# A change to a kernel

A Trainium2 kernel in raw Bass. Each change is traced through the code before it is run; then its result is given, and at the end why.

## The inputs

From the reference program:

~~~python
D_MODEL = 1024
BATCH = 1
SEQ = 1024
DEPTH = 1
CONV_WIDTH = D_MODEL // 2
RWKV_WIDTH = D_MODEL - CONV_WIDTH
RWKV_HEAD = 64
RWKV_HEADS = RWKV_WIDTH // RWKV_HEAD
CONV_K = 31
DECAY_LORA = 64
A_LORA = 64
GATE_LORA = 160
D_FF = 2816
FFN_CONV_K = 3
N_RWKV_IN = 3 * RWKV_WIDTH + DECAY_LORA + A_LORA + GATE_LORA
N_IN = 2 * CONV_WIDTH + N_RWKV_IN
RWKV_SPLITS = (RWKV_WIDTH, 2 * RWKV_WIDTH, 3 * RWKV_WIDTH,
               3 * RWKV_WIDTH + DECAY_LORA, 3 * RWKV_WIDTH + DECAY_LORA + A_LORA)
RMS_EPS = 1e-6
LN_EPS = 1e-5
LNX_EPS = 64e-5
DEPTH_2 = 2
HEAD_DIM = 64
ATTN_WIDTH = D_MODEL
N_Q_HEADS = ATTN_WIDTH // HEAD_DIM
N_KV_HEADS = N_Q_HEADS // 4
Q_PER_KV = N_Q_HEADS // N_KV_HEADS
KV_WIDTH = N_KV_HEADS * HEAD_DIM
WINDOW = 128
ATTN_BLOCK = 128
D_INNER = D_MODEL
SSM_HEAD_DIM = 64
N_SSM_HEADS = D_INNER // SSM_HEAD_DIM
N_SSM_GROUPS = 2
SSM_HEADS_PER_GROUP = N_SSM_HEADS // N_SSM_GROUPS
D_STATE = 128
CONV_WIDTH_2 = 4
CHUNK = 128
RMS_EPS_2 = 1e-5
def setup_inputs(seed=0):
    out = dict(first_inputs(seed))
    for name, value in second_inputs(seed + 1).items():
        if name != "x":
            out[name + "_2"] = value
    return out
def setup_inputs(seed=0):
    import zlib
    import numpy as np
    out = dict(_drawn_inputs(seed))
    spreads = {}
    factors = {'mix_post_g': 3.131,
     'conv_dw_b': 6.601,
     'conv_ln_g': 3.947,
     'conv_ln_b': 8.0,
     'w2': 4.409,
     'k_k': 4.347,
     'k_a': 3.777,
     'lnx_g': 5.781,
     'lnx_b': 8.0,
     'ffn_pre_g': 2.762,
     'ffn_post_g': 3.897,
     'ffn_dw_b': 6.919,
     'conv_b_2': 5.768,
     'd_skip_2': 2.752,
     'ssm_norm_w_2': 8.0,
     'sinks_2': 5.386}
    for name, (base, spread) in spreads.items():
        noise = np.random.default_rng([zlib.crc32(name.encode()), seed]).standard_normal(out[name].shape)
        drawn = base * np.exp(spread * noise) if base else spread * noise
        out[name] = __import__('jax').numpy.asarray(drawn.astype(out[name].dtype))
    for name, factor in factors.items():
        out[name] = (out[name] * factor).astype(out[name].dtype)
    return out
~~~

## The kernel

This version passes the check below. Parts that the changes do not touch are left out, as marked.

~~~python
from collections import namedtuple
from contextlib import ExitStack
import numpy as np
import concourse.bass as bass
from concourse import mybir
F32 = mybir.dt.float32
F32R = mybir.dt.float32r
ACT = mybir.ActivationFunctionType
ALU = mybir.AluOpType
AX = mybir.AxisListType.X
P = 128
T = 1024
D = 1024
TT = T // P
KT = D // P
NH = T // 2
CW = 512
CT = CW // P
CONV_K = 31
CPAD = CONV_K - 1
HD = 64
RH = CW // HD
LORA = 64
GLORA = 160
# ... lines 25 to 27 left out
FT = D_FF // P
# ... lines 29 to 32 left out
KVW = KVH * HD
DI = 1024
SH = DI // HD
# ... lines 36 to 47 left out
COLS = {}
# ... lines 49 to 85 left out
def alloc(m, ctx, name, shape, dtype=F32):
    m.tensors += 1
    return ctx.enter_context(m.nc.sbuf_tensor(f"{name}_sb{m.tensors}", shape, dtype))
def on_the_right(m, ctx, name, shape):
    m.tensors += 1
    return ctx.enter_context(m.nc.sbuf_tensor(f"{name}_sb{m.tensors}", shape, F32, side="right"))
# ... lines 92 to 94 left out
        self.ctx = ExitStack()
        self.tensors = 0
        self.phases = 0
        self.used = []
# ... lines 99 to 101 left out
    m.PS = m.ctx.enter_context(nc.psum_tensor("PS", [P, 8, 512], F32))
# ... lines 103 to 108 left out
    m.HT = None
    m.col = lambda name, k=0, n=1: m.cols[:, COLS[name][0] + k:COLS[name][0] + k + n]
    m.const = lambda name: m.consts[:, CONSTS[name][0]:CONSTS[name][0] + CONSTS[name][1]]
# ... lines 112 to 114 left out
        self.eng, self.sem, self.n = eng, sem, 0
# ... lines 116 to 119 left out
def phase(m, names):
    m.phases += 1
    handles = [m.nc.alloc_semaphore(f"{n}_{m.phases}") for n in names.split()]
    m.used += handles
    return namedtuple("Signals", names)(*handles)
def recycle(m):
    m.nc.clear_and_free_semaphores(m.used)
    m.used = []
# ... lines 128 to 133 left out
    def load(self, sp, k):
        at = 3 * D * self.sub
        sp.dma_start(self.slots[k], self.m.t.ada_w[k * P:(k + 1) * P, at:at + 2 * D]).then_inc(self.k_in[k], 16)
# ... lines 137 to 159 left out
        m.nc.vector.tensor_tensor(by_group(both), turned, by_group(m.col("ada_b", 2 * KT * i, 2 * KT)), ALU.add
                                  ).then_inc(s.biased, 1)
# ... lines 162 to 166 left out
def bank2(m, b, rows=P):
    return m.PS[0:rows, 2 * b:2 * b + 2, :].rearrange("p a b -> p (a b)")
class NormedIn:
    signals = "in0 in1 in2 in3 in4 in5 in6 in7 sq eps rooted rstd normed turned high free low low_dve"
    ada_signals = " par_in ident_in const_in silu " + AdaRows.signals
    def __init__(self, m, src, norm, HH, HL, X, ev, ada_room=None):
        self.m, self.src, self.norm, self.HH, self.HL = m, src, norm, HH, HL
        self.X, self.ev = X, ev.rearrange("p (a b) -> p a b", a=2)
        self.s = s = phase(m, self.signals + (self.ada_signals if ada_room else ""))
        self.x_in = [s.in0, s.in1, s.in2, s.in3, s.in4, s.in5, s.in6, s.in7]
        self.ada = AdaRows(m, s, norm, ada_room[:-1], KT - 1, ada_room[-1]) if ada_room else None
        self.rstd, self.eps = m.small[:, TT:2 * TT], m.small[:, 2 * TT:2 * TT + 1]
# ... lines 179 to 184 left out
    def sync(self, sp, first_weights=None):
# ... lines 186 to 223 left out
    def scalar(self, act):
# ... lines 225 to 230 left out
        for k in range(TT):
# ... lines 232 to 236 left out
            nc.scalar.activation(self.rstd[:, k:k + 1], self.sums[:, k:k + 1], ACT.Sqrt, scale=1.0 / D,
                                 bias=self.eps).then_inc(s.rooted, 1)
# ... lines 239 to 241 left out
        for n in range(2 * KT):
            scale, shift = self.scale_shift(n)
# ... lines 244 to 246 left out
    def vector(self, dve):
# ... lines 248 to 257 left out
        for n in range(2 * KT):
            scale, shift = self.scale_shift(n)
# ... lines 260 to 268 left out
    def gpsimd(self, pool, steps):
        s = self.s
        for n in steps:
# ... lines 272 to 274 left out
            self.m.nc.gpsimd.tensor_tensor(self.HL[self.at(n)], self.ev[:, n % 2], self.HH[self.at(n)],
                                           ALU.subtract).then_inc(s.low, 1)
def half_product(m, pe, WH, WL, HH, HL, bank, half, ready=None):
    for k in range(KT):
        if ready:
            ready(pe, half, k)
        for a, b in ((WH, HH), (WH, HL), (WL, HH)):
# ... lines 282 to 288 stand in the diff
        WH = alloc(m, ctx, "w_high", [P, 2, KT, P], F32R)
# ... lines 290 to 299 stand in the diff
        jobs += others
        N = len(jobs)
        column = {"u": 0, "gate": CW, "rkv": 2 * CW, "lora": 5 * CW}
        width = lambda job: GLORA - P if job == ("lora", 2) else P
        rows = width
        gates = [j for j in jobs if j[0] == "gate"]
        us = [j for j in jobs if j[0] == "u"]
        shifts = [j for j in jobs if j[0] in ("rkv", "lora")]
        pair = lambda n: n % 4
        rkv = lambda i: V[:, i - 2 * CT] if i >= 2 * CT else RKQ[:, i]
        def free(eng, n):
# ... lines 311 to 315 left out
            else:
                eng.wait_ge(s.shifted, shifts.index(job) + 1)
        @block.sync
        def _(sp):
            def load(n):
                at, w = column[jobs[n][0]] + jobs[n][1] * P, width(jobs[n])
                sp.dma_start(RAW[:, n % 2, :, 0:w], t.w_in[:, at:at + w].rearrange("(k p) n -> p k n", p=P)
                             ).then_inc(raw_in[n % 2], 16)
            h.sync(sp, load)
# ... lines 325 to 330 stand in the diff
                if n == 1:
                    h.gpsimd(pool, range(2 * KT))
                pool.wait_ge(raw_in[n % 2], 16 * (n // 2 + 1))
                if n >= 2:
                    pool.wait_ge(s.tile, n - 1)
                nc.gpsimd.tensor_copy(WH[:, n % 2], RAW[:, n % 2]).then_inc(s.whigh, 1)
                pool.wait_ge(s.whigh, n + 1)
                nc.gpsimd.tensor_tensor(WL[:, n % 2], RAW[:, n % 2], WH[:, n % 2], ALU.subtract).then_inc(s.split, 1)
        @block.tensor
        def _(pe):
            h.tensor(pe, 0)
            for n in range(N):
# ... lines 343 to 345 left out
                for half in range(2):
# ... lines 347 to 349 left out
                    last = half_product(m, pe, WH[:, n % 2], WL[:, n % 2], HH, HL, 2 * pair(n) + half, half,
# ... lines 351 to 353 left out
        def _(act):
            h.scalar(act)
            act.wait_ge(s.om, 1)
            for n, (kind, i) in enumerate(jobs):
# ... lines 358 to 363 stand in the diff
                    nc.scalar.activation(rkv(i), bank2(m, pair(n)), ACT.Identity, scale=om[:, i:i + 1]
                                         ).then_inc(s.part, 1)
                else:
# ... lines 367 to 376 stand in the diff
            h.vector(dve)
            v.tensor_scalar(om[:], m.col("mu", 0, 15), -1.0, 1.0, ALU.mult, ALU.add).then_inc(s.om, 1)
            v.memset(U[:, :, 0:CPAD], 0.0).then_inc(s.pad, 1)
            dve.wait_ge(s.pad, 1)
            taps = []
            def tap():
                q, k = taps.pop(0)
                out, u = MIX[:, q], U[:, q % 2, k:k + T]
# ... lines 385 to 391 left out
            for n, (kind, i) in enumerate(jobs):
# ... lines 393 to 401 left out
                elif kind in ("rkv", "lora"):
                    at = i if kind == "rkv" else 12 + i
                    r = rows((kind, i))
                    dst = rkv(i)[:, 1:T] if kind == "rkv" else LO[0:r, i, 1:T]
                    dve.wait_ge(s.part, shifts.index((kind, i)) + 1)
                    v.scalar_tensor_tensor(out=dst, in0=bank2(m, pair(n), r)[:, 0:T - 1],
                                           scalar=m.col("mu", at)[0:r], in1=dst, op0=ALU.mult, op1=ALU.add
                                           ).then_inc(s.shifted, 1)
                for _ in range(min(8, len(taps))):
# ... lines 411 to 435 stand in the diff
        Q = lambda q: RKQ[:, 2 * CT + q]
        eps = m.small[:, 0:1]
        both = m.small[:, 32:32 + 2 * KT]
# ... lines 439 to 560 stand in the diff
                                     m.const("ident")[rows(g), rows(g)], start=True, stop=True)
            last.then_inc(s.rkt, 1)
            ada(14)
            ada(15)
            pe.wait_ge(s.gmul, 1)
            pe.wait_ge(s.bonus, 1)
            for g in range(4):
                last = pe.matmul(PS[:, g, :], m.const("headpick")[rows(g), 0:P], GROW[rows(g)], start=True, stop=True)
# ... lines 569 to 718 stand in the diff
            dve.wait_ge(s.rows_in, 128)
            dve.wait_ge(s.a_used, 2 * KT)
# ... lines 721 to 727 stand in the diff
        BR = alloc(m, ctx, "b_products", [P, 2, RH, 2, CH])
        GR = alloc(m, ctx, "k_products", [P, 2, RH, 2, CH])
        N2 = alloc(m, ctx, "n_parts", [P, 2, 2 * RH * CH])
# ... lines 731 to 743 left out
        LNX = LO[:, 0].rearrange("p (a c) -> p a c", a=2)
# ... lines 745 to 753 left out
        steps = [("PB", 2, "dve", 1.2), ("N", 2, "dve", 0.6), ("TRa", 2, "act", 1.8), ("SQ1a", 1, "dve", 1.0),
# ... lines 755 to 763 left out
        for k in range(TT + 2):
            at, g, used = k * whole / 2, k % 2, {b: -1 for b in range(4)}
# ... lines 766 to 782 left out
        count, filled, emptied, before, last_in, done = {"act": 0, "dve": 0}, {}, {}, {}, {}, 0
        for k, g, name, eng, banks in plan:
# ... lines 785 to 962 left out
            def square(k):
                empty(act, (k, k % 2, "Y"))
                nc.scalar.activation(Y2k(k), Yk(k), ACT.Square).then_inc(s.squared, 1)
# ... lines 966 to 1018 left out
        def _(pool):
            def gain(k):
                y, rows = Yk(k), lambda i: LNX[:, i].rearrange("p (q c) -> p q c", q=CT)
# ... lines 1022 to 1030 left out
            for k in range(TT):
# ... lines 1032 to 1035 left out
                nc.gpsimd.tensor_tensor(
                    VBk(k).rearrange("p f (a c) -> p f a c", a=2),
                    tok[:, g, 0].rearrange("p (f a c) -> p f a c", f=CT, a=2),
                    bonus[:, k * RH:(k + 1) * RH].rearrange("p (f a) -> p f a", a=2).unsqueeze(3).to_broadcast(
# ... lines 1040 to 1045 stand in the diff
        def _(dve):
            do = Chain(dve, s.chain)
            v = nc.vector
            v.memset(m.small[:, 0:1], LNX_EPS).then_inc(s.eps, 1)
# ... lines 1050 to 1053 left out
            wide = lambda ap: ap.unsqueeze(3).to_broadcast([P, CT, 2, HD])
# ... lines 1055 to 1116 left out
            for part in (y_variance, y_normed, y_gated):
                part(TT - 1)
def out_projection(m, tiles, w, GM, X, dst):
    nc, t, PS = m.nc, m.t, m.PS
    with ExitStack() as ctx:
        WH = alloc(m, ctx, "wo_high", [P, KT, D], F32R)
        WL = alloc(m, ctx, "wo_low", [P, KT, D], F32R)
        RAW = alloc(m, ctx, "wo_raw", [P, 2, D])
        TH = alloc(m, ctx, "mix_high", [P, KT, NH], F32R)
# ... lines 1126 to 1132 stand in the diff
        G = TT // 2
        passes = ((TH, WH), (TH, WL), (TL, WH))
        @block.sync
        def _(sp):
# ... lines 1137 to 1143 stand in the diff
                sp.dma_start(dst[k * P:(k + 1) * P], X[:, k]).then_inc(s.stored, 16)
            sp.wait_ge(s.stored, 16 * TT)
        @block.tensor
        def _(pe):
# ... lines 1148 to 1165 left out
            for k in range(G, TT):
                pe.wait_ge(s.ps_free, k - G + 1)
                for q in range(KT):
                    if k == G:
                        pe.wait_ge(s.low, KT + q + 1)
                    for half in range(2):
                        last = product(k, q, half)
                last.then_inc(s.prod, 1)
        @block.scalar
        def _(act):
            def part(n):
# ... lines 1177 to 1182 stand in the diff
                nc.scalar.copy(WH[:, q], RAW[:, q % 2]).then_inc(s.whigh, 1)
                part(q)
            act.wait_ge(s.eps, 1)
            for q in range(KT):
                part(KT + q)
            for k in range(TT):
                act.wait_ge(s.prod, k + 1)
                nc.scalar.activation(junk[:], bank2(m, k % G), ACT.Square, accum_out=ss[:, k:k + 1]
                                     ).then_inc(s.squared, 1)
# ... lines 1192 to 1219 left out
def up_projection(m, MID, HH, HL, h):
    nc, t, PS = m.nc, m.t, m.PS
    with ExitStack() as ctx:
        RAW = alloc(m, ctx, "up_raw", [P, 2, KT, P])
# ... lines 1224 to 1227 left out
        raw_in = [s.raw0, s.raw1]
        block = ctx.enter_context(nc.Block())
        col = lambda name, at: m.cols[:, bass.ds(at + COLS[name][0], 1)]
# ... lines 1231 to 1308 left out
def down_projection(m, MID, GM, src, dst, ahead):
    nc, t, PS = m.nc, m.t, m.PS
    SLOTS, LAST = 5, 4
# ... lines 1312 to 1315 left out
        RAW = alloc(m, ctx, "down_raw", [P, 2, NH])
# ... lines 1317 to 1321 left out
        raw_in = [s.raw0, s.raw1]
        block = ctx.enter_context(nc.Block())
        ss, base, rstd, eps = (m.small[:, 2 * i * TT:2 * (i + 1) * TT] for i in range(4))
        eps = eps[:, 0:1]
        steps = [(half, q) for half in range(2) for q in range(FT)]
# ... lines 1327 to 1437 left out
        self.src = w[:, at:at + P].rearrange("(k p) n -> p k n", p=P)
        self.ahead_in = m.nc.alloc_semaphore(f"ahead_in_{layer}")
    def load(self, sp):
        sp.dma_start(self.raw, self.src).then_inc(self.ahead_in, 16)
class TurnedIn:
    def __init__(self, m, HH, HL):
        self.m, self.HH, self.HL = m, HH, HL
# ... lines 1445 to 1472 left out
        self.rows = alloc(m, ctx, "dt_rows", [P, 2, SH])
# ... lines 1474 to 1529 left out
def projections_and_attention(m, layer, w, sinks, HH, HL, x, step, attn_d, xbc_d, gate_d, primed):
    nc, t, PS = m.nc, m.t, m.PS
    G4 = 4
    with ExitStack() as ctx:
        KH = alloc(m, ctx, "k", [P, 4, T])
        V = alloc(m, ctx, "v", [P, TT, KVW])
        RAW = alloc(m, ctx, "w_raw", [P, 3, KT, P])
# ... lines 1537 to 1550 left out
        raw_in, stage, bias_in = [s.raw0, s.raw1, s.raw2], [s.stage0, s.stage1], [s.bias0, s.bias1]
        block = ctx.enter_context(nc.Block())
        units = [(g, nb) for g in range(KVH) for nb in range(TT)]
        N = len(units)
        lo = lambda nb: P if nb == 0 else 0
        first = [("k", 0), ("k", 1), ("v", 0), ("v", 1), ("dt", 0), ("q", 0), ("q", 1), ("za", 0), ("za", 1)]
# ... lines 1557 to 1562 left out
        jobs = first + beside
# ... lines 1564 to 1568 left out
        before = {job: sum(o[0] in ("xbc", "zs") for o in staged[:j] if slot[o] == slot[job])
                  for j, job in enumerate(staged)}
# ... lines 1571 to 1577 left out
        pair = lambda n: 2 + n % 2
# ... lines 1579 to 1762 left out
            def exps(u):
                g, nb = units[u]
                act.wait_ge(s.neg, u + 1)
                nc.scalar.activation(ES[:, u % 2], ES[:, u % 2], ACT.Exp).then_inc(s.exps, 1)
                for i in range(G4):
                    p = SC[:, u % 2, i, lo(nb):2 * P]
                    nc.scalar.activation(p, p, ACT.Exp, bias=NM[:, u % 2, i:i + 1],
                                         accum_out=DN[:, u % 2, i:i + 1]).then_inc(s.exps, 1)
# ... lines 1771 to 1873 left out
    nc, t, PS, HT = m.nc, m.t, m.PS, m.HT
# ... lines 1875 to 1877 left out
        SQ = alloc(m, ctx, "gated_squares", [P, KT, P])
# ... lines 1879 to 1890 left out
        eps = m.small[:, 0:1]
# ... lines 1892 to 1901 left out
        count, filled, emptied, before, last_in = {"act": 0, "dve": 0}, {}, {}, {}, {}
# ... lines 1903 to 1912 left out
        wide = lambda ap, c: ap[:, c * SH:(c + 1) * SH].unsqueeze(2).to_broadcast([P, SH, HD])
# ... lines 1914 to 2072 left out
def mix_and_norm(m, layer, w, ln_g, ln_b, attn_d, src, dst, ahead):
    nc, t, PS, HT = m.nc, m.t, m.PS, m.HT
    Q = 2 * KT
    SLOTS, BACK, LAST = 4, 8, 5
    with ExitStack() as ctx:
# ... lines 2078 to 2080 left out
        RAW = alloc(m, ctx, "w_raw", [P, 2, NH])
# ... lines 2082 to 2086 left out
        a_in, raw_in = [s.a_in0, s.a_in1], [s.raw0, s.raw1]
        block = ctx.enter_context(nc.Block())
        sums = m.small[:, 0:2 * TT].rearrange("p (a b) -> p a b", a=2)
        minus_mean, rstd, squares, eps = (m.small[:, i * TT:(i + 1) * TT] for i in range(2, 6))
        eps = eps[:, 0:1]
        X = HT
        tiles = list(range(KT, Q)) + list(range(KT))
# ... lines 2094 to 2183 left out
        def _(dve):
# ... lines 2185 to 2200 left out
            def centre(k):
                dve.wait_ge(s.added, TT + k + 1)
                v.tensor_scalar(minus_mean[:, k:k + 1], sums[:, 0, k:k + 1], sums[:, 1, k:k + 1], -1.0 / D, ALU.add,
                                ALU.mult).then_inc(s.centre, 1)
# ... lines 2205 to 2223 left out
def first_block(m, gate, x_mid, dst, ahead):
    nc, t = m.nc, m.t
    with ExitStack() as whole:
        GM = [gate, on_the_right(m, whole, "gate", [P, D])[:]]
        with ExitStack() as mixing:
# ... lines 2229 to 2234 stand in the diff
                    HH = alloc(m, parts, "h_high", [P, KT, T], F32R)
                    with ExitStack() as early:
                        ADA = alloc(m, early, "ada_rows", [P, KT, T])
                    HL = alloc(m, parts, "h_low", [P, KT, T], F32R)
# ... lines 2239 to 2253 stand in the diff
            MID = alloc(m, ctx, "mid", [P, FT, T])
            with ExitStack() as parts:
                HH, HL = (alloc(m, parts, n, [P, KT, T], F32R) for n in ("h_high", "h_low"))
                up_projection(m, MID, HH, HL, NormedIn(m, x_mid, 1, HH, HL, MID[:, 0:TT], MID[:, TT]))
            down_projection(m, MID, GM[1], x_mid, dst, ahead)
def second_layer(m, i, src, dst, primed, after):
# ... lines 2260 to 2263 left out
    with ExitStack() as whole:
        DT, DA, NA, EI, DE, CD = (alloc(m, whole, n, [P, TT * SH]) for n in ("dt", "dta", "na", "ei", "de", "cd"))
        with ExitStack() as ctx:
            HH, HL = (alloc(m, ctx, n, [P, KT, T], F32R) for n in ("x_high", "x_low"))
# ... lines 2268 to 2280 left out
    m.HT = alloc(m, m.ctx, "HT_2", [P, KT, T])
# ... lines 2282 to 2286 left out
def laid_out(inputs):
# ... lines 2288 to 2293 left out
    ada = a["ada_b"][0].reshape(6, D)
# ... lines 2295 to 2335 left out
~~~

## The check

Each version is built for the chip and then run in the instruction-level simulator with its race detector on. The run must end, and the outputs must be finite and agree with the reference within bounds. A version can fail by a data race, a semaphore race, a deadlock, NaN or inf, wrong values, a read of memory that it has not written, or a refusal by the build. The simulator fills memory that was never written with NaN and refuses most reads of bytes that still belong to an earlier tile.

## Change 1, to the kernel above

~~~diff
--- before.py
+++ after.py
@@ -282,7 +282,7 @@
             last = pe.matmul(m.PS[:, bank, :], a[:, k], b[:, k, half * NH:(half + 1) * NH],
                              start=k == 0 and a is WH and b is HH, stop=k == KT - 1 and a is WL)
     return last
-def in_projection(m, MIX, RKQ, V, LO, HH, HL, h):
+def in_projection(m, MIX, RKQ, V, LO, WA, G2, HH, HL, h):
     nc, t, PS = m.nc, m.t, m.PS
     with ExitStack() as ctx:
         RAW = alloc(m, ctx, "w_raw", [P, 2, KT, P])
@@ -290,10 +290,10 @@
         WL = alloc(m, ctx, "w_low", [P, 2, KT, P], F32R)
         om = alloc(m, ctx, "one_minus_mu", [P, 15])
         U = RKQ[:, 2 * CT:3 * CT].rearrange("p (a b) t -> p a (b t)", a=2)[:, :, 0:CPAD + T]
-        s = phase(m, "raw0 raw1 whigh split tile om pad sig gated part shifted conv")
+        s = phase(m, "raw0 raw1 small_in whigh split tile om pad sig gated part shifted conv")
         raw_in = [s.raw0, s.raw1]
         block = ctx.enter_context(nc.Block())
-        jobs, others = [], [("rkv", i) for i in range(3 * CT)] + [("lora", i) for i in range(3)]
+        jobs, others = [], [("lora", i) for i in range(3)] + [("rkv", i) for i in range(3 * CT)]
         for q in range(CT):
             jobs += [("gate", q), ("u", q)] + others[:3]
             others = others[3:]
@@ -325,6 +325,12 @@
             for n in range(2, N):
                 sp.wait_ge(s.split, n - 1)
                 load(n)
+                if n == 4:
+                    sp.dma_start(WA[0:LORA], t.w2).then_inc(s.small_in, 16)
+                    sp.dma_start(WA[LORA:P], t.a2).then_inc(s.small_in, 16)
+                    sp.dma_start(G2[:, 0], t.g2[0:P]).then_inc(s.small_in, 16)
+                    sp.dma_start(G2[0:GLORA - P, 1], t.g2[P:GLORA]).then_inc(s.small_in, 16)
+            sp.wait_ge(s.small_in, 64)
         @block.gpsimd
         def _(pool):
             for n in range(N):
@@ -358,6 +364,11 @@
                 if kind == "u":
                     continue
                 act.wait_ge(s.tile, n + 1)
+                if n == 10:
+                    for j in range(3):
+                        r = (LORA, P, GLORA - P)[j]
+                        act.wait_ge(s.shifted, shifts.index(("lora", j)) + 1)
+                        nc.scalar.activation(LO[0:r, j], LO[0:r, j], ACT.Sigmoid if j else ACT.Tanh)
                 if kind == "gate":
                     nc.scalar.activation(MIX[:, i], bank2(m, pair(n)), ACT.Sigmoid).then_inc(s.sig, 1)
                 elif kind == "rkv":
@@ -367,10 +378,6 @@
                     r = rows((kind, i))
                     nc.scalar.activation(LO[0:r, i], bank2(m, pair(n), r), ACT.Identity,
                                          scale=om[0:r, 12 + i:13 + i]).then_inc(s.part, 1)
-            for i in range(3):
-                r = (LORA, P, GLORA - P)[i]
-                act.wait_ge(s.shifted, len(shifts) - 2 + i)
-                nc.scalar.activation(LO[0:r, i], LO[0:r, i], ACT.Sigmoid if i else ACT.Tanh)
         @block.vector
         def _(dve):
             v = nc.vector
@@ -411,25 +418,24 @@
                     tap()
             while taps:
                 tap()
-def mixing_operands(m, MIX, RKQ, LO, GM, G2, A, CS, PC, bonus):
+def mixing_operands(m, MIX, RKQ, LO, WA, GM, G2, A, CS, PC, bonus, LB):
     nc, t, PS = m.nc, m.t, m.PS
     QW = 2 * P
+    SLOTS = 3
     with ExitStack() as ctx:
-        WA = alloc(m, ctx, "lora_w", [P, CW])
-        SQ = alloc(m, ctx, "squares", [P, T])
-        RKP = alloc(m, ctx, "rk_products", [P, T])
+        SQ = alloc(m, ctx, "squares", [P, 2, T])
         EX = alloc(m, ctx, "exps", [P, 2, 2, T])
-        LB = alloc(m, ctx, "ln_wide", [P, T])
         LM, KN, BO = (alloc(m, ctx, n, [P, QW]) for n in ("ln_stat", "key_norm", "bonus_rows"))
         om = alloc(m, ctx, "one_minus_ka", [P, CT])
         rk_sel = alloc(m, ctx, "rk_select", [P, CT, 32])
-        SLOT = alloc(m, ctx, "ada_slots", [P, 2, 2 * D])
-        AROW, GROW = SQ[:, 0:512], SQ[:, 512:T]
+        SLOT = alloc(m, ctx, "ada_slots", [P, SLOTS, 2 * D])
+        RKP = SQ[:, 1]
+        AROW, GROW = GM[1][:, 0:512], GM[1][:, 512:D]
         GB, GG = GM[0][:, 0:512], GM[0][:, 512:D]
-        s = phase(m, "w_in g_in rows_in a_in0 a_in1 a_used sq ss kroot kfloor kinv knb kkn lns lnm lnb lnc centred lnq lnss "
-                     "lnroot lnr scaled z sig eps sel ka kmod rk scan ex ex_used rks rkc rkt bonus acopy aturn abias "
+        s = phase(m, "rows_in a_in0 a_in1 a_in2 a_used sq ss kroot kfloor kinv knb kkn lns lnm lnb lnc centred lnq lnss "
+                     "lnroot lnr z sig eps sel ka kmod rk scan ex rks rkc rkt bonus acopy aturn abias "
                      "kq signed ex_done gadd gmul gb")
-        a_in = [s.a_in0, s.a_in1]
+        a_in = [s.a_in0, s.a_in1, s.a_in2]
         block = ctx.enter_context(nc.Block())
         R = lambda q: RKQ[:, q]
         K = lambda q: RKQ[:, CT + q]
@@ -439,122 +445,128 @@
         rows = lambda g: slice(32 * g, 32 * g + 32)
         part = lambda g: slice(QW * g, QW * (g + 1))
         pair = lambda n: PS[:, 2 * n:2 * n + 2, :].rearrange("p a b -> p (a b)")
-        wide = PS[:, 6:8, :]
+        wide = lambda n: PS[:, 2 * n:2 * n + 2, :]
         as_wide = lambda ap: ap.rearrange("p (a b) -> p a b", a=2)
         @block.sync
         def _(sp):
             def load(j):
                 k = j % KT
                 if j < KT:
-                    src, dst = t.ada_w[k * P:(k + 1) * P, 3 * D:5 * D], SLOT[:, j % 2]
+                    src, dst = t.ada_w[k * P:(k + 1) * P, 3 * D:5 * D], SLOT[:, j % SLOTS]
                 else:
                     src = t.ada_w[k * P:(k + 1) * P].rearrange("p (a n) -> p a n", n=D)[:, 2:6:3]
-                    dst = SLOT[:, j % 2].rearrange("p (a n) -> p a n", a=2)
-                sp.dma_start(dst, src).then_inc(a_in[j % 2], 16)
-            load(0)
-            sp.dma_start(WA[0:LORA], t.w2).then_inc(s.w_in, 16)
-            sp.dma_start(WA[LORA:P], t.a2).then_inc(s.w_in, 16)
-            load(1)
-            for g in range(4):
-                i, n = g // 2, (g % 2) * 512
-                at = (2 + 3 * i) * D + n
-                gain = (t.mix_post_g, t.ffn_post_g)[i]
-                sp.dma_start(GB[rows(g)], t.ada_b[:, at:at + 512].to_broadcast([32, 512])).then_inc(s.rows_in, 16)
-                sp.dma_start(GG[rows(g)], gain[:, n:n + 512].to_broadcast([32, 512])).then_inc(s.rows_in, 16)
-            sp.dma_start(G2[:, 0], t.g2[0:P]).then_inc(s.g_in, 16)
-            sp.dma_start(G2[0:GLORA - P, 1], t.g2[P:GLORA]).then_inc(s.g_in, 16)
-            for j in range(2, 2 * KT):
-                sp.wait_ge(s.a_used, j - 1)
+                    dst = SLOT[:, j % SLOTS].rearrange("p (a n) -> p a n", a=2)
+                sp.dma_start(dst, src).then_inc(a_in[j % SLOTS], 16)
+            for j in range(SLOTS):
                 load(j)
-            sp.wait_ge(s.g_in, 32)
+            for j in range(SLOTS, 2 * KT):
+                sp.wait_ge(s.a_used, j - SLOTS + 1)
+                load(j)
+                if j < SLOTS + 4:
+                    g = j - SLOTS
+                    i, n = g // 2, (g % 2) * 512
+                    at = (2 + 3 * i) * D + n
+                    gain = (t.mix_post_g, t.ffn_post_g)[i]
+                    sp.dma_start(GB[rows(g)], t.ada_b[:, at:at + 512].to_broadcast([32, 512])).then_inc(s.rows_in, 16)
+                    sp.dma_start(GG[rows(g)], gain[:, n:n + 512].to_broadcast([32, 512])).then_inc(s.rows_in, 16)
         @block.tensor
         def _(pe):
             def quarters(bank, left, src, first, last_one):
                 for g in range(4):
                     last = pe.matmul(PS[rows(g), bank, 0:QW], left, src[:, part(g)], start=first, stop=last_one)
                 return last
-            def spread(banks, q, src, sem, count):
+            def spread(n, q, src, sem, count):
                 pick = m.const("headpick")[:, q * P:(q + 1) * P]
-                for n in range(2):
+                for a in range(2):
                     for b in range(2):
-                        g = 2 * b + n
-                        last = pe.matmul(PS[:, banks[b], part(n)], pick[rows(g)], src[rows(g)], start=True, stop=True)
+                        g = 2 * b + a
+                        last = pe.matmul(PS[:, 2 * n + b, part(a)], pick[rows(g)], src[rows(g)], start=True, stop=True)
                     last.then_inc(sem, 1)
-                    if n == 0:
+                    if a == 0:
                         pe.wait_ge(sem, count)
             def ada(j):
-                pe.wait_ge(a_in[j % 2], 16 * (j // 2 + 1))
+                pe.wait_ge(a_in[j % SLOTS], 16 * (j // SLOTS + 1))
                 if j == KT:
                     pe.wait_ge(s.abias, 1)
                 k = j % KT
                 for g in range(4):
                     last = pe.matmul(PS[rows(g), 5, :], m.silu_c[:, k:k + 1].to_broadcast([P, 32]),
-                                     SLOT[:, j % 2, g * 512:(g + 1) * 512], start=k == 0, stop=k == KT - 1)
+                                     SLOT[:, j % SLOTS, g * 512:(g + 1) * 512], start=k == 0, stop=k == KT - 1)
                 last.then_inc(s.a_used, 1)
             def z(q):
-                pe.wait_ge(s.sig, 2 * q)
+                if q:
+                    pe.wait_ge(s.sig, 2 * q)
                 for half in range(2):
                     for side in range(2):
                         at = slice(LORA * side, LORA * side + LORA)
                         last = pe.matmul(PS[:, 2 * side + half, :], WA[at, q * P:(q + 1) * P],
                                          LO[at, 0, half * NH:(half + 1) * NH], start=True, stop=True)
                 last.then_inc(s.z, 1)
+            def key_sum(q):
+                pe.wait_ge(s.sq, q + 1)
+                quarters(4, m.const("headsel")[:, 32 * q:32 * q + 32], SQ[:, q % 2], q == 0, q == CT - 1).then_inc(s.ss, 1)
+            def key_spread(q):
+                if q:
+                    pe.wait_ge(s.kkn, q)
+                spread(3, q, KN, s.knb, 2 * q + 1)
             def rk_sum(q):
                 pe.wait_ge(s.rk, q + 1)
                 quarters(4, rk_sel[:, q], RKP, q == 0, q == CT - 1).then_inc(s.rks, 1)
             def ln_sum(q):
-                if q == 0:
-                    pe.wait_ge(s.lnc, 1)
                 pe.wait_ge(s.lnq, q + 1)
-                quarters(6, m.const("ones")[:, 0:32], SQ, q == 0, q == CT - 1).then_inc(s.lnss, 1)
+                quarters(0, m.const("ones")[:, 0:32], SQ[:, 0], q == 0, q == CT - 1).then_inc(s.lnss, 1)
+            z(0)
             for q in range(CT):
                 last = quarters(6, m.const("ones")[:, 0:32], MIX[:, q], q == 0, q == CT - 1)
             last.then_inc(s.lns, 1)
-            for q in range(CT):
-                pe.wait_ge(s.sq, q + 1)
-                quarters(4, m.const("headsel")[:, 32 * q:32 * q + 32], SQ, q == 0, q == CT - 1).then_inc(s.ss, 1)
+            key_sum(0)
+            key_sum(1)
+            ada(0)
+            key_sum(2)
+            key_sum(3)
+            z(1)
+            ada(1)
             pe.wait_ge(s.lnm, 1)
-            spread((6, 7), 0, LM, s.lnb, 1)
-            ada(0)
+            spread(3, 0, LM, s.lnb, 1)
+            z(2)
+            ada(2)
+            z(3)
+            ada(3)
             pe.wait_ge(s.kinv, 1)
-            for q in range(CT):
-                if q >= 2:
-                    pe.wait_ge(s.kkn, q - 1)
-                spread((2 * (q % 2), 2 * (q % 2) + 1), q, KN, s.knb, 2 * q + 1)
-                if q % 2:
-                    ada(q // 2 + 1)
-            pe.wait_ge(s.w_in, 32)
-            pe.wait_ge(s.kkn, CT)
-            for q in range(CT):
-                z(q)
-                ada(q + 3)
+            pe.wait_ge(s.lnc, 1)
+            key_spread(0)
+            ada(4)
+            ada(5)
+            pe.wait_ge(s.sig, 2 * CT)
+            ln_sum(0)
+            ln_sum(1)
+            ada(6)
             pe.wait_ge(s.kroot, 1)
             pe.wait_ge(s.sel, 2)
             rk_sum(0)
+            key_spread(1)
+            ln_sum(2)
+            ln_sum(3)
             ada(7)
-            last = None
             pe.wait_ge(s.acopy, 1)
             for c in range(4):
                 last = pe.transpose(PS[:, 5, c * P:(c + 1) * P], AROW[:, c * P:(c + 1) * P], m.const("ident"))
             last.then_inc(s.aturn, 1)
+            ada(8)
             rk_sum(1)
-            ada(8)
-            ln_sum(0)
+            key_spread(2)
             ada(9)
-            ln_sum(1)
+            ada(10)
             rk_sum(2)
-            ada(10)
-            ln_sum(2)
+            key_spread(3)
             ada(11)
-            ln_sum(3)
+            pe.wait_ge(s.lnr, 1)
+            spread(1, 0, LM, s.lnb, 3)
+            ada(12)
             rk_sum(3)
-            ada(12)
-            pe.wait_ge(s.lnr, 1)
-            pe.wait_ge(s.lnc, 1)
-            spread((6, 7), 0, LM, s.lnb, 3)
             ada(13)
+            pe.wait_ge(s.lnc, 2)
             pe.wait_ge(s.rkc, 1)
-            pe.wait_ge(s.sig, 2 * CT)
             for a in range(2):
                 for g in range(4):
                     last = pe.matmul(PS[:, g, 32 * a:32 * a + 32], BO[rows(g), a * P:(a + 1) * P],
@@ -569,150 +581,135 @@
             last.then_inc(s.gb, 1)
         @block.scalar
         def _(act):
+            def square(q):
+                if q >= 2:
+                    act.wait_ge(s.ss, q - 1)
+                nc.scalar.activation(SQ[:, q % 2], K(q), ACT.Square, scale=m.col("k_k", q)).then_inc(s.sq, 1)
+            def decay_and_rate(q):
+                act.wait_ge(s.z, q + 1)
+                nc.scalar.activation(CS[:, q], pair(0), ACT.Sigmoid, bias=m.col("w0", q)).then_inc(s.sig, 1)
+                nc.scalar.activation(A[:, q], pair(1), ACT.Sigmoid, bias=m.col("a0", q)).then_inc(s.sig, 1)
             def exps(q):
                 act.wait_ge(s.scan, q + 1)
+                act.wait_ge(s.kmod, min(q + 3, CT))
                 if q >= 2:
-                    act.wait_ge(s.ex_used, q - 1)
+                    act.wait_ge(s.ex_done, q - 1)
                 nc.scalar.activation(EX[:, q % 2, 0], CS[:, q], ACT.Exp, scale=DECAY).then_inc(s.ex, 1)
                 nc.scalar.activation(EX[:, q % 2, 1], CS[:, q], ACT.Exp, scale=-DECAY).then_inc(s.ex, 1)
             def ln_square(q):
                 act.wait_ge(s.centred, q + 1)
+                act.wait_ge(s.ss, CT)
                 if q:
                     act.wait_ge(s.lnss, q)
-                nc.scalar.activation(SQ[:], MIX[:, q], ACT.Square).then_inc(s.lnq, 1)
-            for q in range(CT):
-                if q:
-                    act.wait_ge(s.ss, q)
-                nc.scalar.activation(SQ[:], K(q), ACT.Square, scale=m.col("k_k", q)).then_inc(s.sq, 1)
-                if q == 1:
-                    act.wait_ge(s.lns, 1)
-                    nc.scalar.mul(LM[:], PS[:, 6, 0:QW], 1.0 / CW).then_inc(s.lnm, 1)
+                nc.scalar.activation(SQ[:, 0], MIX[:, q], ACT.Square).then_inc(s.lnq, 1)
+            square(0)
+            square(1)
+            decay_and_rate(0)
+            act.wait_ge(s.lns, 1)
+            nc.scalar.mul(LM[:], PS[:, 6, 0:QW], 1.0 / CW).then_inc(s.lnm, 1)
+            square(2)
+            square(3)
             act.wait_ge(s.ss, CT)
             nc.scalar.activation(KN[:], PS[:, 4, 0:QW], ACT.Sqrt).then_inc(s.kroot, 1)
+            decay_and_rate(1)
             act.wait_ge(s.lnb, 2)
-            nc.scalar.copy(as_wide(LB[:]), wide).then_inc(s.lnc, 1)
-            for q in range(CT):
-                act.wait_ge(s.z, q + 1)
-                nc.scalar.activation(CS[:, q], pair(0), ACT.Sigmoid, bias=m.col("w0", q)).then_inc(s.sig, 1)
-                nc.scalar.activation(A[:, q], pair(1), ACT.Sigmoid, bias=m.col("a0", q)).then_inc(s.sig, 1)
+            nc.scalar.copy(as_wide(LB[:]), wide(3)).then_inc(s.lnc, 1)
+            decay_and_rate(2)
+            decay_and_rate(3)
             exps(0)
+            ln_square(0)
+            ln_square(1)
             exps(1)
-            act.wait_ge(s.a_used, KT)
-            nc.scalar.copy(AROW, PS[:, 5, :]).then_inc(s.acopy, 1)
-            act.wait_ge(s.aturn, 1)
-            ln_square(0)
-            exps(2)
-            ln_square(1)
             ln_square(2)
-            exps(3)
             ln_square(3)
             act.wait_ge(s.lnss, CT)
             act.wait_ge(s.eps, 1)
-            nc.scalar.activation(LM[:], PS[:, 6, 0:QW], ACT.Sqrt, scale=1.0 / CW, bias=eps).then_inc(s.lnroot, 1)
+            act.wait_ge(s.lnb, 2)
+            nc.scalar.activation(LM[:], PS[:, 0, 0:QW], ACT.Sqrt, scale=1.0 / CW, bias=eps).then_inc(s.lnroot, 1)
+            act.wait_ge(s.a_used, KT)
+            nc.scalar.copy(AROW, PS[:, 5, :]).then_inc(s.acopy, 1)
+            exps(2)
+            exps(3)
+            act.wait_ge(s.lnb, 4)
+            act.wait_ge(s.centred, CT)
+            nc.scalar.copy(as_wide(LB[:]), wide(1)).then_inc(s.lnc, 1)
             act.wait_ge(s.rks, CT)
             nc.scalar.copy(BO[:], PS[:, 4, 0:QW]).then_inc(s.rkc, 1)
-            act.wait_ge(s.lnb, 4)
-            act.wait_ge(s.centred, CT)
-            nc.scalar.copy(as_wide(LB[:]), wide).then_inc(s.lnc, 1)
-            for q in range(CT):
-                act.wait_ge(s.scaled, q + 1)
-                nc.scalar.activation(MIX[:, q], MIX[:, q], ACT.Silu, scale=m.col("conv_ln_g", q),
-                                     bias=m.col("conv_ln_b", q))
             act.wait_ge(s.gb, 1)
             act.wait_ge(s.gmul, 1)
             nc.scalar.copy(GM[0], flat(PS[:, 0:2, :]))
             nc.scalar.copy(GM[1], flat(PS[:, 2:4, :]))
         @block.gpsimd
         def _(pool):
-            v = nc.gpsimd
-            def centre(q):
-                v.tensor_tensor(MIX[:, q], MIX[:, q], LB[:], ALU.subtract).then_inc(s.centred, 1)
-            def rk(q):
-                pool.wait_ge(s.kmod, q + 1)
-                if q:
-                    pool.wait_ge(s.rks, q)
-                v.tensor_tensor(RKP[:], R(q), K(q), ALU.mult).then_inc(s.rk, 1)
-            def decayed(q):
-                pool.wait_ge(s.ex, 2 * q + 2)
-                pool.wait_ge(s.rk, q + 1)
-                v.tensor_tensor(R(q), R(q), EX[:, q % 2, 1], ALU.mult).then_inc(s.ex_used, 1)
             pool.wait_ge(s.lnc, 1)
             for q in range(CT):
-                centre(q)
-            rk(0)
-            rk(1)
-            decayed(0)
-            rk(2)
-            decayed(1)
-            rk(3)
-            decayed(2)
-            decayed(3)
-            pool.wait_ge(s.lnc, 2)
-            for q in range(CT):
-                v.tensor_tensor(MIX[:, q], MIX[:, q], LB[:], ALU.mult).then_inc(s.scaled, 1)
+                nc.gpsimd.tensor_tensor(MIX[:, q], MIX[:, q], LB[:], ALU.subtract).then_inc(s.centred, 1)
         @block.vector
         def _(dve):
             v = nc.vector
-            steps = [0, 0, 0]
             def first(q):
                 dve.wait_ge(s.sig, 2 * q + 2)
                 if q >= 2:
-                    dve.wait_ge(s.ex_done, q - 1)
+                    dve.wait_ge(s.kmod, q - 1)
                 v.tensor_scalar(EX[:, q % 2, 0], A[:, q], m.col("k_a", q), om[:, q:q + 1], ALU.mult, ALU.add
                                 ).then_inc(s.ka, 1)
-                v.tensor_tensor_scan(CS[:, q], m.const("chunk_row"), CS[:, q], 0.0, ALU.mult, ALU.add)
+                v.tensor_tensor_scan(CS[:, q], m.const("chunk_row"), CS[:, q], 0.0, ALU.mult, ALU.add).then_inc(s.scan, 1)
                 dve.wait_ge(s.ka, q + 1)
                 v.tensor_tensor(K(q), K(q), EX[:, q % 2, 0], ALU.mult).then_inc(s.kmod, 1)
-                dve.wait_ge(s.kmod, q + 1)
-                v.sem_inc(s.scan, 1)
-                v.scalar_tensor_tensor(out=A[:, q], in0=A[:, q], scalar=-1.0, in1=Q(q), op0=ALU.mult, op1=ALU.mult
-                                       ).then_inc(s.signed, 1)
             def second(q):
                 ex1, ex2 = EX[:, q % 2, 0], EX[:, q % 2, 1]
                 by_chunk = lambda ap: ap.rearrange("p (c n) -> p c n", n=CH)
+                dve.wait_ge(s.knb, 2 * q + 2)
+                v.tensor_tensor(Q(q), Q(q), pair(3), ALU.mult).then_inc(s.kkn, 1)
+                dve.wait_ge(s.kmod, q + 1)
+                if q:
+                    dve.wait_ge(s.rks, q)
+                else:
+                    dve.wait_ge(s.ss, CT)
+                v.tensor_tensor(RKP, R(q), K(q), ALU.mult).then_inc(s.rk, 1)
+                dve.wait_ge(s.kkn, q + 1)
+                v.scalar_tensor_tensor(out=A[:, q], in0=A[:, q], scalar=-1.0, in1=Q(q), op0=ALU.mult, op1=ALU.mult
+                                       ).then_inc(s.signed, 1)
                 dve.wait_ge(s.ex, 2 * q + 2)
+                dve.wait_ge(s.rk, q + 1)
+                v.tensor_tensor(R(q), R(q), ex2, ALU.mult)
+                v.tensor_tensor(K(q), K(q), ex1, ALU.mult)
                 dve.wait_ge(s.signed, q + 1)
                 v.tensor_tensor(by_chunk(Q(q))[:, :, 1:CH], by_chunk(Q(q))[:, :, 1:CH], by_chunk(ex2)[:, :, 0:CH - 1],
                                 ALU.mult)
-                v.tensor_tensor(A[:, q], A[:, q], ex1, ALU.mult)
                 v.tensor_copy(PC[:, q], ex2[:, CH - 1::CH])
-                dve.wait_ge(s.rk, q + 1)
-                v.tensor_tensor(K(q), K(q), ex1, ALU.mult).then_inc(s.ex_done, 1)
+                v.tensor_tensor(A[:, q], A[:, q], ex1, ALU.mult).then_inc(s.ex_done, 1)
             v.memset(eps, LN_EPS).then_inc(s.eps, 1)
             for q in range(CT):
                 v.tensor_scalar(Q(q), K(q), m.col("k_k", q), None, ALU.mult).then_inc(s.kq, 1)
             v.tensor_scalar(om[:], m.col("k_a", 0, CT), -1.0, 1.0, ALU.mult, ALU.add).then_inc(s.sel, 1)
             v.tensor_tensor(rk_sel[:], m.const("headsel").rearrange("p (q c) -> p q c", c=32),
                             m.col("r_k", 0, CT).unsqueeze(2).to_broadcast([P, CT, 32]), ALU.mult).then_inc(s.sel, 1)
+            dve.wait_ge(s.sel, 2)
+            dve.wait_ge(s.kq, CT)
+            dve.wait_ge(s.sq, CT)
+            first(0)
             dve.wait_ge(s.kroot, 1)
             v.tensor_scalar(KN[:], KN[:], 1e-12, None, ALU.max).then_inc(s.kfloor, 1)
             dve.wait_ge(s.kfloor, 1)
             v.reciprocal(KN[:], KN[:]).then_inc(s.kinv, 1)
-            dve.wait_ge(s.kq, CT)
-            for q in range(CT):
-                dve.wait_ge(s.knb, 2 * q + 2)
-                v.tensor_tensor(Q(q), Q(q), pair(q % 2), ALU.mult).then_inc(s.kkn, 1)
-            dve.wait_ge(s.sel, 2)
-            dve.wait_ge(s.kkn, CT)
-            first(0)
-            first(1)
+            for q in range(1, CT):
+                first(q)
             second(0)
+            second(1)
+            dve.wait_ge(s.lnroot, 1)
+            v.reciprocal(LM[:], LM[:]).then_inc(s.lnr, 1)
             dve.wait_ge(s.aturn, 1)
             turned = PS[:, 5, :].rearrange("p (c g a) -> p g c a", c=4, g=4)[:, :, :, 0]
             by_group = lambda ap: ap.rearrange("p (g c) -> p g c", g=4)
             v.tensor_tensor(by_group(both), turned, by_group(m.col("ada_b", 2 * KT, 2 * KT)), ALU.add
                             ).then_inc(s.abias, 1)
-            first(2)
-            second(1)
-            first(3)
+            second(2)
+            dve.wait_ge(s.abias, 1)
             v.tensor_copy(m.mod_shift[:, 1], both[:, 0:KT])
-            dve.wait_ge(s.abias, 1)
             v.scalar_tensor_tensor(out=m.mod_scale[:, 1], in0=both[:, KT:2 * KT], scalar=1.0,
                                    in1=m.col("pre_g", KT, KT), op0=ALU.add, op1=ALU.mult)
-            second(2)
             second(3)
-            dve.wait_ge(s.lnroot, 1)
-            v.reciprocal(LM[:], LM[:]).then_inc(s.lnr, 1)
             dve.wait_ge(s.rkt, 1)
             v.tensor_copy(bonus[:].rearrange("p (g a h) -> p g a h", g=4, a=2),
                           PS[:, 0:4, 0:64].rearrange("p g (a h) -> p g a h", a=2)[:, :, :, 0:RH]).then_inc(s.bonus, 1)
@@ -721,7 +718,7 @@
             v.tensor_tensor(GROW, PS[:, 5, :], GB, ALU.add).then_inc(s.gadd, 1)
             dve.wait_ge(s.gadd, 1)
             v.tensor_tensor(GROW, GROW, GG, ALU.mult).then_inc(s.gmul, 1)
-def rwkv_recurrence(m, RKQ, V, A, PC, LO, G2, bonus):
+def rwkv_recurrence(m, RKQ, V, A, PC, LO, G2, bonus, MIX, LB):
     nc, t, PS = m.nc, m.t, m.PS
     with ExitStack() as ctx:
         tok = m.HT[:, 4:8].rearrange("p (g a) (b c) -> p g (a b) c", g=2, b=2)
@@ -1040,6 +1037,8 @@
                         [P, CT, 2, HD]), ALU.mult).then_inc(s.bonus, 1)
                 if k >= 2:
                     gain(k - 2)
+                    if k - 2 < CT:
+                        nc.gpsimd.tensor_tensor(MIX[:, k - 2], MIX[:, k - 2], LB[:], ALU.mult)
             for k in (TT - 2, TT - 1):
                 gain(k)
         @block.vector
@@ -1126,7 +1125,7 @@
         TL = alloc(m, ctx, "mix_low", [P, KT, NH], F32R)
         tmp = alloc(m, ctx, "scaled", [P, 2, D])
         junk = alloc(m, ctx, "junk", [P, D])
-        s = phase(m, "raw0 raw1 x_in eps whigh wlow high low used prod rooted squared ps_free done stored")
+        s = phase(m, "raw0 raw1 x_in eps whigh wlow high low used prod rooted squared ps_free done stored gate")
         raw_in = [s.raw0, s.raw1]
         block = ctx.enter_context(nc.Block())
         ss, rstd, eps = m.small[:, 0:TT], m.small[:, TT:2 * TT], m.small[:, 2 * TT:2 * TT + 1]
@@ -1137,7 +1136,8 @@
             for q in range(KT):
                 if q >= 2:
                     sp.wait_ge(s.wlow, q - 1)
-                sp.dma_start(RAW[:, q % 2], w[q * P:(q + 1) * P]).then_inc(raw_in[q % 2], 16)
+                at = (q + CT) % KT * P
+                sp.dma_start(RAW[:, q % 2], w[at:at + P]).then_inc(raw_in[q % 2], 16)
             sp.dma_start(X[:], t.x.rearrange("(k p) n -> p k n", p=P)).then_inc(s.x_in, 16)
             for k in range(TT):
                 sp.wait_ge(s.done, 2 * k + 2)
@@ -1177,6 +1177,11 @@
                 g, q = n // KT, n % KT
                 if g:
                     act.wait_ge(s.used, q + 1)
+                if q >= CT and not g:
+                    i = q - CT
+                    nc.scalar.activation(tiles[q], tiles[q], ACT.Silu, scale=m.col("conv_ln_g", i),
+                                         bias=m.col("conv_ln_b", i)).then_inc(s.gate, 1)
+                    act.wait_ge(s.gate, i + 1)
                 nc.scalar.copy(TH[:, q], tiles[q][:, g * NH:(g + 1) * NH]).then_inc(s.high, 1)
             for q in range(KT):
                 act.wait_ge(raw_in[q % 2], 16 * (q // 2 + 1))
@@ -2229,6 +2234,8 @@
             MIX = alloc(m, mixing, "mix", [P, CT, T])
             V = alloc(m, mixing, "values", [P, CT, T])
             with ExitStack() as operands:
+                WA = on_the_right(m, operands, "lora_w", [P, CW])
+                G2 = on_the_right(m, operands, "g2", [P, 2, CW])
                 LO = alloc(m, operands, "lora", [P, 3, T])
                 RKQ = alloc(m, operands, "rkq", [P, 3 * CT, T])
                 with ExitStack() as parts:
@@ -2239,15 +2246,16 @@
                     slots = [flat(at[:, 2 * i:2 * i + 2]) for at, n in ((MIX, 2), (RKQ[:, 2 * CT:3 * CT], 2), (ADA, 4))
                              for i in range(n)]
                     h = NormedIn(m, t.x, 0, HH, HL, RKQ[:, 0:TT], V[:, 0], slots + [V[:, 1, 0:512]])
-                    in_projection(m, MIX, RKQ, V, LO, HH, HL, h)
+                    in_projection(m, MIX, RKQ, V, LO, WA, G2, HH, HL, h)
                 m.HT = alloc(m, operands, "HT", [P, KT, T])
                 with ExitStack() as inner:
-                    G2 = alloc(m, inner, "g2", [P, 2, CW])
+                    LB = alloc(m, inner, "ln_wide", [P, T])
                     PC = alloc(m, inner, "chunk_decay", [P, CT, T // CH])
                     bonus = alloc(m, inner, "bonus", [P, TT * RH])
-                    mixing_operands(m, MIX, RKQ, LO, GM, G2, m.HT[:, 0:CT], m.HT[:, CT:2 * CT], PC, bonus)
-                    rwkv_recurrence(m, RKQ, V, m.HT[:, 0:CT], PC, LO, G2, bonus)
-            tiles = [MIX[:, q] for q in range(CT)] + [V[:, q] for q in range(CT)]
+                    mixing_operands(m, MIX, RKQ, LO, WA, GM, G2, m.HT[:, 0:CT], m.HT[:, CT:2 * CT], PC,
+                                    bonus, LB)
+                    rwkv_recurrence(m, RKQ, V, m.HT[:, 0:CT], PC, LO, G2, bonus, MIX, LB)
+            tiles = [V[:, q] for q in range(CT)] + [MIX[:, q] for q in range(CT)]
             out_projection(m, tiles, t.w_out, GM[0], alloc(m, mixing, "x_tokens", [P, TT, D]), x_mid)
         recycle(m)
         with ExitStack() as ctx:
~~~

### Trace

1. Inventory, in diff order.
 - `in_projection` takes WA and G2, adds `small_in`, and puts the three lora jobs before the rkv jobs.
 - SP issues four DMAs into WA/G2 at n == 4. ACT applies tanh/sigmoid to LO at n == 10 instead of after the loop.
 - `mixing_operands`: SLOT gets 3 slots, SQ 2 halves with RKP = `SQ[:, 1]`, and AROW/GROW move into GM[1]. LB becomes an argument. w_in, g_in, scaled and ex_used go; a_in2 comes. The engine programs are rewritten: z on banks 0-3, key sums and rk sums on 4, ada on 5, LN sums on 6 then 0, spreads on 6/7 then 2/3.
 - `rwkv_recurrence`: Pool multiplies MIX by LB.
 - `out_projection`: w rows rotate, SiLU moves here with semaphore `gate`, and tiles are V then MIX.
 - `first_block`: WA and G2 go on the right side; LB is in `inner`.

2. Job list. CT = 4 gives gate0, u0, lora0-2 (n = 2..4), gate1, u1, rkv0-2, gate2 at n = 10, and N = 23. n = 10 is not a "u", so `continue` does not skip the new block. Its waits are shifted >= 1, 2, 3. DVE supplies these from jobs 2..4, whose `part` increments ACT has already issued. No cycle.

3. Does lora2 (width 32) read unwritten bytes? Pool copies all of `RAW[:, n % 2]`. At n = 4 the slot is 0, filled 128 wide by jobs 0 and 2, so columns 32-127 hold finite old data. Only `bank2(m, pair(n), r)` with r = 32 is read. The load follows `sp.wait_ge(s.split, n - 1)` = 3, so job 2's reads are over. The column is 2560 + 256 + 32 = 2848 = N_IN.

4. WA/G2: the last SP line is `sp.wait_ge(s.small_in, 64)`, which is 4 x 16, so all four have landed before the next block. LO row 0 rates (64:128) are left linear and 0:64 get tanh, with r = LORA.

5. PE start. z(0) fills banks 0-3: side 0 uses partitions 0-63 into banks 0 and 1, side 1 partitions 64-127 into 2 and 3. Two row tiles never share a bank. z(q) later waits sig >= 2q, after ACT read both pairs. ACT order is square 0, 1, decay 0, LM from bank 6, square 2 (ss >= 1), square 3 (ss >= 2), KN from bank 4, decay 1. PE gives ss 1..4 before z(1), so both streams move.

6. Bank 6/7 reuse. The first spread waits lnm (bank 6 read). `key_spread(0)` comes after `pe.wait_ge(s.lnc, 1)`, when LB has been copied out. key_spread(1..3) wait kkn >= q, after DVE read pair(3). Inside each spread, the wait on knb/lnb at 2q+1 (3 for the second LM spread) separates the two row tiles of a bank. Clean.

7. Bank 0: `ln_sum(0)` follows sig >= 8. Its reader, `LM` Sqrt, increments lnroot. DVE turns that into lnr, and PE waits lnr before spread(1) on banks 2/3. The bonus matmuls need lnc >= 2 and rkc, so banks 0-3 and 4 have been read.

8. Does RKP in SQ half 1 collide with the key squares? `second(0)` waits ss >= 4; later ones wait rks >= q. LN squares use half 0, wait ss >= 4, then lnss >= q. PE's rk_sum(q) waits rk >= q+1. Disjoint or ordered throughout.

9. EX slots. `first(2)` writes slot 0 after kmod >= 1, and `first(3)` slot 1 after kmod >= 2. exps(0) waits kmod >= 3 and exps(1) kmod >= 4, so no key factor is still to come in that slot. exps(2) waits ex_done >= 1, exps(3) ex_done >= 2. ex_done sits on the last product of `second`, while the R, K, Q and PC readers precede it without their own increment. The Trainium skill's VectorE page says the next op does not start until the pipe empties, though that is no visibility fence; these are reads of EX finished before the last op starts, so the WAR holds. Their results are read only in a later block.

10. Same-engine reads after writes on DVE. Q product: kkn waited before `A = -A*Q`. K: kmod waited before RKP. R and K overwritten after rk >= q+1. Q and A after signed. om and rk_sel after sel >= 2. The scan result goes to ACT by scan's own increment. `both` is read after abias. Every one has a wait.

11. Could the middle of the PE stream lock? rk_sum(0) needs second(0), which needs knb 2, already issued. ln_sum(2) needs ACT past exps(1), which needs only kmod 4. acopy follows lnss 4 and a_used 8, both issued. ada(8) needs abias: DVE must finish second(1) with knb 4 (key_spread(1)), rks 1 and ex 4, then lnroot and aturn. All are upstream. key_spread(2) needs kkn 2, rk_sum(2) rk 3 with ex 6; exps(2) follows acopy. spread(1) needs lnr. rk_sum(3) needs knb 8 and rks 3. ACT's lnb >= 4 comes from before rk_sum(3), and exps(3) has already run. No cycle.

12. ada slots: load j waits a_used >= j-2, i.e. ada(j-3) done. The count for j = 15 is 16*6, with loads 0, 3, .., 15 on slot 0. One DMA per slot semaphore is in flight. rows_in gets 8 x 16 = 128, the value DVE waits for.

13. GM[1] as scratch: AROW is fully written by ACT before the transposes (acopy). GROW is written after a_used 16 and rows_in, and read by PE after gmul. The final copy into GM[1] waits gb and gmul, so PE has finished reading. GB/GG in GM[0] have the same cover.

14. LB and MIX: Pool centring waits lnc 1, which lies after PE's lns read. ACT's second LB copy waits centred 4. In recurrence k = 2..5 scales MIX 0..3 once each, in a later block; LB lives in `inner` across it. No wait is needed among disjoint tiles.

15. Output: `at = (q + CT) % KT * P` gives 512 for q = 0 (V) and 0 for q = 4 (MIX), matching the tile order. SiLU runs only for g = 0 and q >= 4, over all T, followed by gate >= i+1, then TH. TL's consumer lines are left out; ordering on high would also cover SiLU. LN then reads gain*centred/std + bias, as before.

16. Space and semaphores. in_projection's large buffers are 16+16+12+48+32+32+24 = 180 KiB, plus 6 new. Mixing is about 186 KiB as well with SLOT 24, SQ 8, EX 16, LB 4. cols, consts and recurrence buffers are left out, so the total against about 208 KiB cannot be formed. Mixing names fall from 46 to 43 and two are added elsewhere: fewer in all.

17. Weighing. No race, cycle or value fault is found on the printed lines. The riskiest new access is RKP over SQ half 1, closed by `dve.wait_ge(s.ss, CT)`, with the EX reuse next, closed by `act.wait_ge(s.kmod, min(q + 3, CT))`. The residue is space that cannot be summed. The version is expected to pass.

Verdict before the run: it passes the check (chance of passing: 84 in 100).

### Result

The version passed the check. It also gave the right result on a Trainium2 chip.

## Why change 1 passed

A near version deadlocked:

~~~text
DeadlockException: Deadlock detected!
simulate(): machine quiescent with 15 timeline(s) still parked — deadlock:
  Core 0: PE waits for ACT, ACT waits for PE.
  The program has branches, so an instruction said to be still to come may never run.
  Core 0: PE is stuck at I-2256 (Matmult, kernel.py:547): acopy_3 (Sem183) is 0 and must be >= 1. ACT I-2428 (TensorCopy, kernel.py:633) would add 1, but comes 5 instructions after I-2421, where ACT is stuck.
  Core 0: ACT is stuck at I-2421 (Activation, kernel.py:606): lnss_3 (Sem167) is 2 and must be >= 3. PE I-2277 (Matmult, kernel.py:476) would add 1, but comes 16 instructions after I-2256, where PE is stuck; 1 more instruction would add to it.
[cut]
~~~

From that version to this one:

~~~diff
--- before.py
+++ after.py
@@ -431,5 +431,5 @@
         SLOT = alloc(m, ctx, "ada_slots", [P, SLOTS, 2 * D])
         RKP = SQ[:, 1]
-        AROW, GROW = EX[:, 0, 1, 0:512], EX[:, 0, 1, 512:T]
+        AROW, GROW = GM[1][:, 0:512], GM[1][:, 512:D]
         GB, GG = GM[0][:, 0:512], GM[0][:, 512:D]
         s = phase(m, "rows_in a_in0 a_in1 a_in2 a_used sq ss kroot kfloor kinv knb kkn lns lnm lnb lnc centred lnq lnss "
@@ -542,9 +542,4 @@
             ln_sum(1)
             ada(6)
-            ada(7)
-            pe.wait_ge(s.acopy, 1)
-            for c in range(4):
-                last = pe.transpose(PS[:, 5, c * P:(c + 1) * P], AROW[:, c * P:(c + 1) * P], m.const("ident"))
-            last.then_inc(s.aturn, 1)
             pe.wait_ge(s.kroot, 1)
             pe.wait_ge(s.sel, 2)
@@ -553,4 +548,9 @@
             ln_sum(2)
             ln_sum(3)
+            ada(7)
+            pe.wait_ge(s.acopy, 1)
+            for c in range(4):
+                last = pe.transpose(PS[:, 5, c * P:(c + 1) * P], AROW[:, c * P:(c + 1) * P], m.const("ident"))
+            last.then_inc(s.aturn, 1)
             ada(8)
             rk_sum(1)
@@ -596,6 +596,4 @@
                     act.wait_ge(s.ex_done, q - 1)
                 nc.scalar.activation(EX[:, q % 2, 0], CS[:, q], ACT.Exp, scale=DECAY).then_inc(s.ex, 1)
-                if q == 2:
-                    act.wait_ge(s.aturn, 1)
                 nc.scalar.activation(EX[:, q % 2, 1], CS[:, q], ACT.Exp, scale=-DECAY).then_inc(s.ex, 1)
             def ln_square(q):
@@ -630,5 +628,4 @@
             nc.scalar.activation(LM[:], PS[:, 0, 0:QW], ACT.Sqrt, scale=1.0 / CW, bias=eps).then_inc(s.lnroot, 1)
             act.wait_ge(s.a_used, KT)
-            act.wait_ge(s.ex_done, 1)
             nc.scalar.copy(AROW, PS[:, 5, :]).then_inc(s.acopy, 1)
             exps(2)
~~~

The easiest place to break is the crossing of PE and ACT around `acopy`. ACT, being an in-order queue, issues `nc.scalar.copy(AROW, PS[:, 5, :])` only after `ln_square(3)`, whose `act.wait_ge(s.lnss, q)` needs 3, and after `act.wait_ge(s.lnss, CT)`, which needs 4. PE supplies those counts in `ln_sum(2)` and `ln_sum(3)`. In this version both stand before `pe.wait_ge(s.acopy, 1)`, and `ada(7)` before it supplies the eighth `a_used`, so the copy can run.

The near version put `ada(7)`, the `acopy` wait and the transposes straight after `ada(6)`, ahead of `ln_sum(2)`. Its message shows the cycle: PE is stuck at I-2256 with `acopy` 0. ACT is stuck at I-2421 with `lnss` 2 and needs 3, which I-2277, 16 instructions behind the stuck PE, would add. The missing `acopy` increment, I-2428, is 5 instructions behind the stuck ACT. The rule comes from the message and the code: an increment behind a blocked wait on its own in-order queue never arrives.

AROW's move from EX to `GM[1]` removes two ACT waits, `ex_done` and `aturn`. Neither is in the reported cycle. Whether the reordering alone would pass is not run.

The trace in hindsight. The forecast was right. Step 11 decided it: "acopy follows lnss 4 and a_used 8, both issued" closes the cycle that the near version had, though the last step named RKP and EX as riskiest.

False in step 11: "exps(1), which needs only kmod 4"; it also waits `scan` >= 2. "rk_sum(2) rk 3 with ex 6": the third RKP product precedes that `ex` wait, so rk 3 needs ex 4, from `second(1)`.

False in step 9: "the next op does not start until the pipe empties"; the VectorE page adds that a next op that is not held starts earlier.

The result settles the space doubt in step 16 and the TL consumer left open in step 15, both of which rested on left-out lines.

To carry over. When a change moves a cross-engine wait within one engine's in-order program, list every increment of that engine which the other engine needs, directly or through a third engine, before it can signal, and check that each is issued ahead of the moved wait.
